# A change to a kernel

A Trainium2 kernel in raw Bass. Each change is traced through the code before it is run; then its result is given, and at the end why.

## The inputs

From the reference program:

~~~python
D_MODEL = 1024
BATCH = 1
SEQ = 256
DEPTH = 2
DEC_BATCH = 1
DEC_SEQ = 256
PAST_LEN = 128
GLA_HEADS = 4
GLA_DK = 64
GLA_DV = 128
GLA_KW = GLA_HEADS * GLA_DK
GLA_WIDTH = GLA_HEADS * GLA_DV
GLA_GATE_RANK = 16
GLA_GATE_TEMP = 16.0
GLA_CHUNK = 64
HY_WIDTH = D_MODEL - GLA_WIDTH
HY_ORDER = 2
HY_DIRS = 2
HY_SHORT = 3
HY_BANDS = 8
HY_EMB = 1 + 2 * HY_BANDS
HY_FFN = 64
HY_N_FILT = HY_ORDER * HY_DIRS * HY_WIDTH
HY_FAST_DECAY = 0.3
HY_SLOW_DECAY = 1.5
HY_DECAY_TARGET = 1e-2
D_FF = -(-8 * D_MODEL // (3 * 256)) * 256
NORM_EPS = 1e-6
IN_SIZES = (GLA_KW, GLA_KW, GLA_WIDTH, GLA_WIDTH, 2 * GLA_GATE_RANK, (HY_ORDER + 1) * HY_WIDTH)
IN_WIDTH = sum(IN_SIZES)
kernel_name = "hybrid_gla_hyena_encoder"
_drawn_inputs = setup_inputs
def setup_inputs(seed: int = 0) -> dict:
    key = jax.random.key(seed)
    keys = jax.random.split(key, 26)
    def nrm(i, shape, scale):
        return scale * jax.random.normal(keys[i], shape, jnp.float32)
    L = DEPTH
    return {
        'x_prompt': nrm(0, (BATCH, SEQ, D_MODEL), 1.0),
        'x_sample': nrm(1, (DEC_BATCH, DEC_SEQ, D_MODEL), 1.0),
        'norm_mix': 1.0 + nrm(2, (L, D_MODEL), 0.02),
        'w_in': nrm(3, (L, D_MODEL, IN_WIDTH), D_MODEL ** -0.5),
        'gla_wg_f': nrm(4, (L, GLA_GATE_RANK, GLA_KW), GLA_GATE_RANK ** -0.5),
        'gla_bg_f': nrm(5, (L, GLA_KW), 0.1),
        'gla_wg_b': nrm(6, (L, GLA_GATE_RANK, GLA_KW), GLA_GATE_RANK ** -0.5),
        'gla_bg_b': nrm(7, (L, GLA_KW), 0.1),
        'gla_norm': 1.0 + nrm(8, (L, GLA_DV), 0.02),
        'hy_conv_w': nrm(9, (L, HY_SHORT, (HY_ORDER + 1) * HY_WIDTH), 0.5),
        'hy_conv_b': nrm(10, (L, (HY_ORDER + 1) * HY_WIDTH), 0.02),
        'hy_w1': nrm(11, (L, HY_EMB, HY_FFN), HY_EMB ** -0.5),
        'hy_b1': nrm(12, (L, HY_FFN), 0.1),
        'hy_freq1': 1.0 + nrm(13, (L, HY_FFN), 0.02),
        'hy_w2': nrm(14, (L, HY_FFN, HY_FFN), HY_FFN ** -0.5),
        'hy_b2': nrm(15, (L, HY_FFN), 0.1),
        'hy_freq2': 1.0 + nrm(16, (L, HY_FFN), 0.02),
        'hy_w3': nrm(17, (L, HY_FFN, HY_N_FILT), 0.01),
        'hy_skip': nrm(18, (L, HY_ORDER, HY_WIDTH), 0.1),
        'hy_norm': 1.0 + nrm(19, (L, HY_WIDTH), 0.02),
        'w_out': nrm(20, (L, D_MODEL, D_MODEL), D_MODEL ** -0.5),
        'norm_ffn': 1.0 + nrm(21, (L, D_MODEL), 0.02),
        'w_gate': nrm(22, (L, D_MODEL, D_FF), D_MODEL ** -0.5),
        'w_up': nrm(23, (L, D_MODEL, D_FF), D_MODEL ** -0.5),
        'w_down': nrm(24, (L, D_FF, D_MODEL), D_FF ** -0.5),
        'norm_final': 1.0 + nrm(25, (D_MODEL,), 0.02),
    }
def setup_inputs(seed=0):
    import zlib
    import numpy as np
    out = dict(_drawn_inputs(seed))
    spreads = {}
    factors = {'gla_bg_f': 3.488,
     'gla_bg_b': 3.5,
     'gla_norm': 5.228,
     'hy_freq1': 3.156,
     'hy_freq2': 2.682,
     'hy_norm': 2.991,
     'norm_ffn': 2.913,
     'norm_final': 2.812}
    for name, (base, spread) in spreads.items():
        noise = np.random.default_rng([zlib.crc32(name.encode()), seed]).standard_normal(out[name].shape)
        drawn = base * np.exp(spread * noise) if base else spread * noise
        out[name] = jnp.asarray(drawn.astype(out[name].dtype))
    for name, factor in factors.items():
        out[name] = (out[name] * factor).astype(out[name].dtype)
    return out
~~~

## The kernel

This version passes the check below. Parts that the changes do not touch are left out, as marked.

~~~python
import math
from contextlib import ExitStack
import numpy as np
import concourse.bass as bass
from concourse import mybir
F32 = mybir.dt.float32
F32R = mybir.dt.float32r
U8 = mybir.dt.uint8
ALU = mybir.AluOpType
ACT = mybir.ActivationFunctionType
P = 128
D_MODEL, SEQ, NSEQ, DEPTH = 1024, 256, 2, 2
TOK = SEQ * NSEQ
HEADS, DK, DV, RANK, TEMP = 4, 64, 128, 16, 16.0
HY, ORDERS = 512, 2
EMB, FFN_HY = 17, 64
# ... lines 17 to 20 left out
CT = HY // P
TT = TOK // P
HALF = D_MODEL // 2
U_GLR = 0
U_OUT = 25
# ... lines 26 to 33 left out
EVACS = [sum(k in ("q", "k", "v", "r") for k, _ in KINDS[:t + 1]) for t in range(U_OUT)]
CONVS = [sum(k in BRANCH for k, _ in KINDS[:t + 1]) for t in range(U_OUT)]
# ... lines 36 to 42 stand in the diff
STEPS = ((0,), (1, 2, 3), (4, 5), (6, 7))
# ... lines 44 to 53 stand in the diff
C_BG = C_GN + 1
C_HN = C_BG + HEADS
C_B1 = C_HN + CT
C_F1 = C_B1 + 1
C_B2 = C_F1 + 1
C_F2 = C_B2 + 1
C_Z = C_F2 + 1
C_MISC = C_Z + HEADS * P
C_W1 = C_MISC
C_W2 = C_W1 + FFN_HY
C_W3 = C_MISC + ORDERS * HY
N_PAR = C_W3 + ORDERS * HY
SKIP_ROW = 64
K_ID = 0
K_FEAT = K_ID + P + P // 2
K_DFT = K_FEAT + SEQ
K_INV = K_DFT + 4 * 2 * P
K_WIN = K_INV + 4 * P
N_CST = K_WIN + 2 * HY
# ... lines 73 to 76 left out
        self.sem, self.per_layer = sem, per_layer
    def at(self, L, n):
        return L * self.per_layer + n
class Steps:
    def __init__(self, sem):
        self.sem, self.n = sem, 0
# ... lines 83 to 85 left out
def build(nc, x_d, units_d, par_d, cst_d, mask_d, gain_d, y_d):
    with ExitStack() as ctx:
        base = (nc.sbuf_base + 63) // 64 * 64
        place = [base]
        def sb(name, cols, dt=F32, at=None):
            size = cols * (1 if dt == U8 else 4)
            off = at
            if at is None:
                off = place[0]
                place[0] += (size + 31) // 32 * 32
            return nc.alloc_sbuf_tensor_at(name, [P, cols], dt, offset=off)
        def sem(name):
            return ctx.enter_context(nc.semaphore(name))
# ... lines 99 to 104 left out
        cst = sb("cst", N_CST)
        mask = sb("mask", 2 * len(MASKED) * P, U8)[:, :].rearrange("p (l d c) -> p l d c", l=len(MASKED), d=2)
        par = sb("par", N_PAR)
        xs_at = place[0]
        xs = sb("xs", 2 * D_MODEL)[:, :].rearrange("p (r d) -> p r d", r=2)
        gain_at = place[0]
        gain = sb("gain", D_MODEL)
# ... lines 112 to 125 left out
        cum = sb("cum", HEADS * TOK)[:, :].rearrange("p (h t) -> p h t", h=HEADS)
        bt = sb("bt", HEADS * TOK)[:, :].rearrange("p (h t) -> p h t", h=HEADS)
# ... lines 128 to 134 left out
        u_at = place[0]
# ... lines 136 to 141 left out
        net_at = u_at + 8 * 4 * TOK
        assert mix + 8 * FT * TOK <= net_at
        ab = [t.rearrange("p (t k) c -> p t k c", t=2) for t in (spec, u[:, 8:12])]
# ... lines 145 to 152 stand in the diff
        silu_r = kf[:, 0]
        rstd = kf[:, 1, 0]
        mg_hi = sb("mg_hi", HEADS * TOK, F32R, at=cum_at)[:, :].rearrange("p (k t) -> p k t", k=HEADS)
        mg_lo = sb("mg_lo", HEADS * TOK, F32R, at=cum_at + 4 * HEADS * TOK)[:, :].rearrange("p (k t) -> p k t", k=HEADS)
# ... lines 157 to 160 left out
        u_seq = u.rearrange("p c (s t) -> p c s t", s=NSEQ)
        ident = cst[:, K_ID:K_ID + P]
        feat = cst[0:EMB, K_FEAT:K_FEAT + SEQ]
        skip_sel = cst[:, K_ID + SKIP_ROW:K_ID + SKIP_ROW + P]
        dft = cst[:, K_DFT:K_INV].rearrange("p (f k c) -> p f k c", f=COMPS, k=2)
        inv = cst[:, K_INV:K_WIN].rearrange("p (f t) -> p f t", f=4)
# ... lines 167 to 176 stand in the diff
        s_hi, s_lo, s_unit = sem("s_hi"), sem("s_lo"), sem("s_unit")
        outp = Signal(sem("s_outp"), TT)
        xres = Signal(sem("s_xres"), 2 * TT)
        xsq = Signal(sem("s_xsq"), 2 * TT)
        xpre = Signal(sem("s_xpre"), TT)
        xrt = Signal(sem("s_xrt"), TT)
        xsd = Signal(sem("s_xsd"), 2 * TT)
        xt = Signal(sem("s_xt"), 2 * TT)
        xhi = Signal(sem("s_xhi"), 2 * TT)
        xlo = Signal(sem("s_xlo"), 2 * TT)
# ... lines 187 to 204 left out
        hidab = Signal(sem("s_hidab"), 1)
        abp = Signal(sem("s_abp"), 8)
        abw = Signal(sem("s_abw"), 8)
        kfp = Signal(sem("s_kfp"), 8)
        kfc = Signal(sem("s_kfc"), 8)
        zp = Signal(sem("s_zp"), 4)
        zabs = Signal(sem("s_zabs"), 4)
        zln = Signal(sem("s_zln"), 4)
        zmin = Signal(sem("s_zmin"), 4)
        scan = Signal(sem("s_scan"), 4)
        btd = Signal(sem("s_btd"), 4)
# ... lines 216 to 226 left out
        vtc = Signal(sem("s_vtc"), 4)
# ... lines 228 to 255 left out
        def _(sp):
            def load_unit(g):
# ... lines 258 to 278 stand in the diff
                        sp.dma_start(par[:, :], par_d[L + 1]).then_inc(s_par, 16)
                    if n == U_DOWN:
                        sp.wait_ge(xsd.sem, xsd.at(2 * L + 2, 0))
                        if L + 1 < DEPTH:
                            sp.wait_ge(abp.sem, abp.at(L + 1, 8))
                        sp.dma_start(gain[:, :], gain_d[2 * L + 2]).then_inc(s_gain, 16)
            for tt in range(TT):
                sp.wait_ge(xsd.sem, xsd.at(2 * DEPTH, 2 * tt + 2))
                sp.dma_start(y_d[tt], x[:, tt]).then_inc(s_y, 16)
            sp.wait_ge(s_y, 16 * TT)
        @block.scalar
        def _(act):
            def hi_unit(g):
# ... lines 292 to 296 left out
                nc.scalar.activation(w_hi[:, g % RING], w_raw[:, g % RAW], ACT.Copy).then_inc(s_hi, 1)
# ... lines 298 to 307 left out
            def x_root(b, tt):
                act.wait_ge(xpre.sem, xpre.at(b, tt + 1))
                act.wait_ge(xsq.sem, xsq.at(b, 2 * tt + 2))
                nc.scalar.activation(rs[:, tt:tt + 1], ss[:, 2 * tt + 1:2 * tt + 2], ACT.Sqrt,
                                     bias=rs[:, TT + tt:TT + tt + 1], scale=1.0 / D_MODEL).then_inc(xrt.sem, 1)
            def x_round(b, tt):
                for n in range(2):
                    act.wait_ge(xt.sem, xt.at(b, 2 * tt + n + 1))
                    nc.scalar.activation(h_hi[:, 4 * n:4 * n + 4, tok(tt)],
                                         ps[:, norm_banks(b)[tt][n], :].rearrange("p (k t) -> p k t", k=4),
                                         ACT.Copy).then_inc(xhi.sem, 1)
            def round_tile(L, n):
                act.wait_ge(normed.sem, normed.at(L, n + 1))
                dst, src = (mg_hi[:, n], silu_r[:, n]) if n < HEADS else (mh_hi[:, n - HEADS], u[:, 8 + n - HEADS])
                nc.scalar.activation(dst, src, ACT.Copy).then_inc(ahi.sem, 1)
            def sine_of(L, n, dst, rows):
                act.wait_ge(turned.sem, turned.at(L, n + 1))
                nc.scalar.activation(dst[0:rows, :], arg[0:rows, :], ACT.Sin).then_inc(sine.sem, 1)
            def filter_copy(L, a, b):
                for n in range(a, b):
                    act.wait_ge(kfp.sem, kfp.at(L, n + 1))
                    nc.scalar.activation(kf[:, n // COMPS, n % COMPS], ps[:, 6 + n % 2, :], ACT.Copy)\
                        .then_inc(kfc.sem, 1)
            def gate_logs(L):
                for h in range(HEADS):
                    act.wait_ge(zp.sem, zp.at(L, h + 1))
                    nc.scalar.activation(zlog[:, h], ps[:, 2 + h, :], ACT.Abs,
                                         bias=par[:, C_BG + h:C_BG + h + 1]).then_inc(zabs.sem, 1)
                for h in range(HEADS):
# ... lines 337 to 347 stand in the diff
                kind, i = KINDS[t]
                if kind == "glr":
                    nc.scalar.activation(glr_t[:, :], b, ACT.Copy).then_inc(glrt.sem, 1)
                elif kind in ("q", "k"):
                    scale, fwd, bwd = (DK ** -0.5, g2, g1) if kind == "q" else (1.0, g1, g2)
                    for n in range(2):
                        h = 2 * i + n
                        rows = slice(DK * n, DK * n + DK)
# ... lines 356 to 358 left out
                elif kind == "v":
                    nc.scalar.activation(u[:, 8 + i], b, ACT.Copy).then_inc(evac.sem, 1)
# ... lines 361 to 364 left out
                else:
                    c = BRANCH[kind] + i
                    if kind == "x2":
                        act.wait_ge(vtp.sem, vtp.at(L, HEADS))
                    nc.scalar.activation(u[:, c], b, ACT.Identity, bias=par[:, C_CB + c:C_CB + c + 1],
                                         scale=par[:, C_CW + 12 + c:C_CW + 13 + c]).then_inc(mid.sem, 1)
# ... lines 371 to 378 left out
            def cross_level(L, h):
# ... lines 380 to 383 left out
                nc.scalar.activation(amat[:, 1, :, 1], ps[:, LC + 1, 0:SEQ].rearrange("p (s i) -> p s i", s=NSEQ),
                                     ACT.Copy).then_inc(cross.sem, 1)
# ... lines 386 to 396 left out
            def v_copy(L, h):
                act.wait_ge(vtp.sem, vtp.at(L, h + 1))
                if h == 0:
                    act.wait_ge(scan.sem, scan.at(L, HEADS))
                nc.scalar.activation(v_tok[:, h].rearrange("p t c -> p (t c)"), ps[:, 6 + h % 2, :],
                                     ACT.Copy).then_inc(vtc.sem, 1)
# ... lines 403 to 407 left out
            def turn_copy(L, i):
                for t in range(2):
                    act.wait_ge(utp.sem, utp.at(L, 2 * i + t + 1))
                    nc.scalar.activation(u_tok[:, t], ps[:, 6 + t, :], ACT.Copy).then_inc(utc.sem, 1)
            def hyena_square(L, s):
                if s == 0:
                    act.wait_ge(gated.sem, gated.at(L, 6))
                    act.wait_ge(ufp.sem, ufp.at(L, 8))
# ... lines 416 to 447 stand in the diff
                        turn_copy(L, T_AT[slot - 1, 1])
                    for h in range(HEADS):
# ... lines 450 to 464 left out
                    if (slot, 0) in V_AT:
                        v_copy(L, V_AT[slot, 0])
# ... lines 467 to 478 stand in the diff
                hi_unit(L * UNITS + U_OUT + 3)
                act.wait_ge(hy_inv.sem, hy_inv.at(L, 1))
# ... lines 481 to 483 left out
                hi_unit(L * UNITS + U_OUT + 4)
# ... lines 485 to 503 left out
                for f in range(FT):
# ... lines 505 to 512 left out
                    nc.scalar.activation(hid_hi[:, f], hid[:, f % 2], ACT.Copy).then_inc(hhi.sem, 1)
                    if L + 1 < DEPTH:
# ... lines 515 to 521 stand in the diff
                x_square(b, 0)
                x_root(b, 0)
                x_square(b, 1)
                x_root(b, 1)
                if L + 1 == DEPTH:
                    for tt in range(2, TT):
# ... lines 528 to 544 left out
        def _(pool):
# ... lines 546 to 558 left out
            def exponents(L, slot):
# ... lines 560 to 563 left out
                if p == 0:
                    pool.wait_ge(btd.sem, btd.at(L, h + 1))
                for l in STEPS[p]:
# ... lines 567 to 570 left out
                    elif l == 4:
                        pool.wait_ge(zp.sem, zp.at(L, HEADS))
# ... lines 573 to 621 left out
        def _(v):
# ... lines 623 to 647 left out
            def x_rest(b, tt, n):
                v.wait_ge(xhi.sem, xhi.at(b, 2 * tt + n + 1))
                nc.vector.tensor_tensor(h_lo[:, 4 * n:4 * n + 4, tok(tt)],
                                        ps[:, norm_banks(b)[tt][n], :].rearrange("p (k t) -> p k t", k=4),
                                        h_hi[:, 4 * n:4 * n + 4, tok(tt)].bitcast(F32),
                                        ALU.subtract).then_inc(xlo.sem, 1)
# ... lines 654 to 670 left out
            def reduce_turn(L, n, rows, bank, b, f):
                t = arg[0:rows, :]
                k = turn[0:rows, :]
                v.wait_ge(net.sem, net.at(L, n + 1))
                if n:
                    v.wait_ge(sine.sem, sine.at(L, n))
                a = dve.next()
                nc.vector.tensor_scalar(t, ps[0:rows, bank, 0:SEQ], par[0:rows, b:b + 1], par[0:rows, f:f + 1],
                                        ALU.add, ALU.mult).then_inc(dve.sem, 1)
                v.wait_ge(dve.sem, a)
                magic = 1.5 * 2.0 ** 23
                a = dve.next()
                nc.vector.tensor_scalar(k, t, 1.0 / (2 * math.pi), magic, ALU.mult, ALU.add).then_inc(dve.sem, 1)
                v.wait_ge(dve.sem, a)
                a = dve.next()
                nc.vector.tensor_scalar(k, k, -magic, None, ALU.add).then_inc(dve.sem, 1)
                v.wait_ge(dve.sem, a)
                for c in TURN_PARTS:
                    a = dve.next()
                    nc.vector.scalar_tensor_tensor(out=t, in0=k, scalar=-c, in1=t, op0=ALU.mult,
                                                   op1=ALU.add).then_inc(dve.sem, 1)
                    v.wait_ge(dve.sem, a)
# ... lines 693 to 714 stand in the diff
                    cols = slice(SEQ * s, SEQ * s + SEQ)
# ... lines 716 to 725 stand in the diff
                    return
                h, p = hp
# ... lines 728 to 755 left out
            def short_conv(L, t):
# ... lines 757 to 763 left out
                nc.vector.scalar_tensor_tensor(out=u_seq[:, c, :, 1:SEQ], in0=b[:, :, 0:SEQ - 1],
                                               scalar=par[:, C_CW + c:C_CW + c + 1], in1=u_seq[:, c, :, 1:SEQ],
                                               op0=ALU.mult, op1=ALU.add).then_inc(dve.sem, 1)
                v.wait_ge(dve.sem, a)
                nc.vector.scalar_tensor_tensor(out=u_seq[:, c, :, 0:SEQ - 1], in0=b[:, :, 1:SEQ],
                                               scalar=par[:, C_CW + 24 + c:C_CW + 25 + c],
                                               in1=u_seq[:, c, :, 0:SEQ - 1],
                                               op0=ALU.mult, op1=ALU.add).then_inc(conv.sem, 1)
            def products(L, n):
# ... lines 773 to 781 left out
                nc.vector.tensor_tensor(spec[:, 2 * d + 1], ui, kr, ALU.mult).then_inc(prd.sem, 1)
            def gating(L, n):
# ... lines 784 to 788 left out
                nc.vector.tensor_tensor(z, ps[:, 6 + b, :].rearrange("p (c e t) -> p c t e", c=2, e=2), z, ALU.mult)\
                    .then_inc(gated.sem, 1)
            def o_sum(L, h):
                v.wait_ge(osq.sem, osq.at(L, h + 1))
                nc.vector.tensor_reduce(oss[:, TT * h:TT * h + TT], ps[:, LA, :].rearrange("p (t c) -> p t c", t=TT),
                                        mybir.AxisListType.X, ALU.add).then_inc(osum.sem, 1)
            def o_gate(L, h):
                v.wait_ge(otp.sem, otp.at(L, h + 1))
# ... lines 797 to 816 stand in the diff
                        short_conv(L, slot - 1)
                    if (slot - 1, 1) in B_AT:
# ... lines 819 to 828 stand in the diff
                    if slot == 21:
                        v.wait_ge(osum.sem, osum.at(L, HEADS))
                        nc.vector.tensor_scalar(oss[:, :], oss[:, :], 1.0 / DV, EPS, ALU.mult, ALU.add)\
                            .then_inc(o_ms.sem, 1)
                    if slot == 22:
# ... lines 834 to 837 left out
                        for h in range(HEADS):
                            nc.vector.tensor_tensor(
                                v_tok[:, h], v_tok[:, h],
                                oss[:, TT * h:TT * h + TT].unsqueeze(2).to_broadcast([P, TT, DV]),
                                ALU.mult).then_inc(osc.sem, 1)
# ... lines 843 to 852 left out
                nc.vector.tensor_scalar(rstd, ps[:, 6, :], 1.0 / HY, EPS, ALU.mult, ALU.add).then_inc(hy_ms.sem, 1)
# ... lines 854 to 856 left out
                for c in range(CT):
                    nc.vector.scalar_tensor_tensor(out=u[:, 8 + c], in0=u[:, 8 + c],
                                                   scalar=par[:, C_HN + c:C_HN + c + 1], in1=rstd,
                                                   op0=ALU.mult, op1=ALU.mult).then_inc(normed.sem, 1)
                norm(2 * L + 1)
                for f in range(FT):
# ... lines 863 to 866 left out
                    nc.vector.tensor_tensor(hid[:, f % 2], ps[:, 3 + 2 * (f % 2), :], sg[:, f % 2], ALU.mult)\
                        .then_inc(hidn.sem, 1)
# ... lines 869 to 883 stand in the diff
            def passes(bank, g, k, act_hi, act_lo, start, stop):
                out = ps[:, bank, :]
# ... lines 886 to 897 left out
            def x_turn(b, tt, release=False):
# ... lines 899 to 906 stand in the diff
                        t.then_inc(xt.sem, 1)
                    elif k == 0 and release:
# ... lines 909 to 939 stand in the diff
                    else:
                        pe.wait_ge(kfc.sem, kfc.at(L, n - 1))
                    for t in range(2):
                        last = nc.tensor.matmul(ps[:, 6 + n % 2, :], dft[:, n % COMPS, t], ab[n // COMPS][:, t, n % 2],
                                                start=t == 0, stop=t == 1)
                    last.then_inc(kfp.sem, 1)
            def low_rank_gates(L):
                for h in range(HEADS):
                    if h == 0:
                        pe.wait_ge(glrt.sem, glrt.at(L, 1))
                    nc.tensor.matmul(ps[:, 2 + h, :], par[:, C_Z + P * h:C_Z + P * h + P], glr_t[:, :],
                                     start=True, stop=True).then_inc(zp.sem, 1)
            def level_step(L, h, p):
                pe.wait_ge(xld.sem, xld.at(L, lvl(h, STEPS[p][-1]) + 1))
# ... lines 954 to 960 stand in the diff
                    for q in range(NSEQ):
                        low, up = slice(SEQ * q, SEQ * q + P), slice(SEQ * q + P, SEQ * q + SEQ)
# ... lines 963 to 989 left out
                for l in (3,) if p == 1 else STEPS[p]:
                    xl = ring[:, lvl(h, l) % FACT]
                    for n in range(TT):
# ... lines 993 to 996 left out
            def turn_v(L, h):
# ... lines 998 to 1004 stand in the diff
                    pe.wait_ge(utc.sem, utc.at(L, 6))
                for n in range(TT):
                    last = nc.tensor.transpose(ps[:, 6 + h % 2, P * n:P * n + P], u[:, 8 + h, tok(n)], ident)
                last.then_inc(vtp.sem, 1)
            def attend(L, h):
                pe.wait_ge(put.sem, put.at(L, 10 * h + 10))
                pe.wait_ge(cross.sem, cross.at(L, h + 1))
                pe.wait_ge(vtc.sem, vtc.at(L, h + 1))
# ... lines 1013 to 1019 left out
            def turn_o(L, h):
                pe.wait_ge(osc.sem, osc.at(L, h + 1))
                for n in range(TT):
                    last = nc.tensor.transpose(ps[:, 2 + h, P * n:P * n + P], v_tok[:, h, n], ident)
                last.then_inc(otp.sem, 1)
            def turn_tokens(L, i):
                o, s = divmod(i, 2)
# ... lines 1027 to 1032 stand in the diff
                if i:
                    pe.wait_ge(prd.sem, prd.at(L, 2 * i))
                for t in range(2):
                    for c in range(CT):
                        last = nc.tensor.transpose(ps[:, 6 + t, P * c:P * c + P],
                                                   u[:, 4 * o + c, SEQ * s + P * t:SEQ * s + P * t + P], ident)
# ... lines 1039 to 1052 left out
            def back(L, n):
# ... lines 1054 to 1057 left out
                if i == 1:
                    pe.wait_ge(vtc.sem, vtc.at(L, HEADS))
# ... lines 1060 to 1073 left out
            def side(L, slot, at):
                if at == 1:
                    hp = step_at(slot - 4)
                    if hp:
                        level_step(L, *hp)
# ... lines 1079 to 1091 stand in the diff
                    turn_tokens(L, T_AT[slot, at])
# ... lines 1093 to 1100 stand in the diff
                    turn_o(L, 3)
                if (slot, at) == (23, 1):
                    if L == 0:
                        pe.wait_ge(s_ones, 1)
                    sum_square(L, 0)
# ... lines 1106 to 1123 stand in the diff
                    pe.wait_ge(s_lo, g + 1)
                    if t >= 2:
# ... lines 1126 to 1128 left out
                        elif kind in BRANCH:
# ... lines 1130 to 1132 left out
                    for k in range(KT):
                        if t == 0 and k % 4 == 0:
                            for tt in range(TT):
                                pe.wait_ge(xlo.sem, xlo.at(2 * L, 2 * tt + k // 4 + 1))
# ... lines 1137 to 1173 left out
                for f in range(FT):
                    for j in range(2):
# ... lines 1176 to 1182 left out
                        for k in range(KT):
                            if f == 0 and j == 0 and k % 4 == 0:
                                for tt in range(TT):
                                    pe.wait_ge(xlo.sem, xlo.at(b, 2 * tt + k // 4 + 1))
                            last = passes(2 + 2 * (f % 2) + j, g, k, h_hi[:, k], h_lo[:, k], k == 0, k == KT - 1)
                        last.then_inc(s_unit, 1)
                    if L + 1 < DEPTH:
                        if f == F_NET1:
                            net_one(L + 1)
# ... lines 1192 to 1200 stand in the diff
                    pe.wait_ge(s_lo, g + 1)
                    pe.wait_ge(hlo.sem, hlo.at(L, f + 1))
                    for tt in range(TT):
                        if f == 0 and tt == 0 and L + 1 < DEPTH:
                            pe.wait_ge(abw.sem, abw.at(L + 1, 8))
# ... lines 1206 to 1232 left out
def constants():
# ... lines 1234 to 1249 left out
    win = np.exp(-pos[:, None] * deltas).reshape(2, P, HY).transpose(1, 0, 2).reshape(P, -1)
    mid = np.zeros((P, SEQ))
    mid[:EMB] = feats.T
    cst = np.concatenate([np.eye(P, P + P // 2), mid, dft, back, win], axis=1).astype(np.float32)
# ... lines 1254 to 1274 left out
def pack_par(a, L):
    par = np.zeros((P, N_PAR), np.float32)
# ... lines 1277 to 1291 left out
        par[rows, C_B2] = a["hy_b2"][L]
        par[rows, C_F2] = a["hy_freq2"][L]
# ... lines 1294 to 1298 left out
def kernel(**inputs):
# ... lines 1300 to 1303 left out
    cst, masks = constants()
# ... lines 1305 to 1321 left out
~~~

## The check

Each version is built for the chip and then run in the instruction-level simulator with its race detector on. The run must end, and the outputs must be finite and agree with the reference within bounds. A version can fail by a data race, a semaphore race, a deadlock, NaN or inf, wrong values, a read of memory that it has not written, or a refusal by the build. The simulator fills memory that was never written with NaN and refuses most reads of bytes that still belong to an earlier tile.

## Change 1, to the kernel above

~~~diff
--- before.py
+++ after.py
@@ -36,7 +36,7 @@
 GROUP = 3
 OUT_BANKS = ((2, 3), (4, 5), (0, 1), (6, 7))
 DOWN_BANKS = ((6, 7), (0, 1), (2, 3), (4, 5))
-START_BANKS = ((2, 3), (4, 5), (2, 3), (4, 5))
+START_BANKS = ((2, 3), (4, 5), (6, 7), (0, 1))
 FREE_BANKS = (0, 1, 6, 7)
 LEVELS = (128, 64, 32, 16, 8, 4, 2, 1)
 MASKED = (16, 8, 4, 2, 1)
@@ -44,10 +44,13 @@
 STEP_OF = (0, 1, 1, 1, 2, 2, 3, 3)
 FACT = 6
 LA, LC = 2, 4
-V_AT = {(6, 0): 0, (11, 1): 1, (16, 0): 2, (17, 0): 3}
+V_AT = {(7, 0): 0, (11, 1): 1, (16, 0): 2, (17, 0): 3}
 T_AT = {(10, 0): 0, (12, 0): 1, (16, 1): 2, (19, 1): 3}
 D_AT = {(10, 1): 0, (11, 0): 1, (15, 0): 2, (15, 1): 3, (18, 1): 4, (19, 0): 5, (21, 0): 6, (21, 1): 7}
 B_AT = {(13, 0): 0, (14, 1): 1, (17, 1): 2, (18, 0): 3, (20, 0): 4, (20, 1): 5, (22, 1): 6, (23, 0): 7}
+W3_AT = {(5, 0): (0, 0), (5, 1): (0, 1), (7, 1): (1, 0), (8, 0): (1, 1)}
+S_AT = ({(6, 0): (0, 2), (6, 1): (2, 4), (8, 1): (4, 6), (9, 0): (6, 8)},
+        {(0, 1): (3, 5), (1, 1): (5, 7), (2, 1): (7, 8)})
 C_CW = 0
 C_CB = C_CW + 3 * 12
 C_GN = C_CB + 12
@@ -145,8 +148,8 @@
         arg = sb("arg", SEQ, at=net_at)
         turn = sb("turn", SEQ, at=net_at + 4 * SEQ)
         hid1 = sb("hid1", SEQ, at=net_at + 8 * SEQ)
-        hid_a = [sb(f"hid_a{L}", SEQ, at=u_at if L == 0 else gain_at) for L in range(DEPTH)]
-        hid_b = [sb(f"hid_b{L}", SEQ, at=(u_at if L == 0 else gain_at) + 4 * SEQ) for L in range(DEPTH)]
+        hid_a = sb("hid_a", SEQ, at=gain_at)
+        hid_b = sb("hid_b", SEQ, at=gain_at + 4 * SEQ)
         glr_t = sb("glr_t", TOK, at=ring_at + 16 * TOK)
         zlog = u[:, 0:HEADS]
         zneg = v_tok.rearrange("p h t c -> p h (t c)")
@@ -167,10 +170,14 @@
         even_odd = ((prod[:, 0], prod[:, 1]), (spec[:, 0], spec[:, 1]))
         win = cst[:, K_WIN:N_CST].rearrange("p (t c) -> p t c", t=2)
         ps = ctx.enter_context(nc.psum_tensor("ps", [P, 8, TOK], F32))
+        def net_bank(L, n):
+            return 6 + n if L == 0 else n
+        def w3_bank(L, n):
+            return 6 + n % 2 if L == 0 else FREE_BANKS[n]
         def norm_banks(b):
             return START_BANKS if b == 0 else OUT_BANKS if b % 2 else DOWN_BANKS
         s_x = [sem(f"s_x{tt}") for tt in range(TT)]
-        s_id, s_win, s_dft, s_inv, s_mask = sem("s_id"), sem("s_win"), sem("s_dft"), sem("s_inv"), sem("s_mask")
+        s_id, s_dft, s_mask = sem("s_id"), sem("s_dft"), sem("s_mask")
         s_ones, s_pre0, s_y = sem("s_ones"), sem("s_pre0"), sem("s_y")
         s_par, s_gain = sem("s_par"), sem("s_gain")
         s_raw = [sem(f"s_raw{j}") for j in range(RAW)]
@@ -258,21 +265,22 @@
                 if g >= RAW:
                     sp.wait_ge(s_lo, g - RAW + 1)
                 sp.dma_start(w_raw[:, g % RAW], units_d[g]).then_inc(s_raw[g % RAW], 16)
-            sp.dma_start(cst[:, 0:K_DFT], cst_d[:, 0:K_DFT]).then_inc(s_id, 16)
-            sp.dma_start(par[:, :], par_d[0]).then_inc(s_par, 16)
-            sp.dma_start(cst[:, K_WIN:N_CST], cst_d[:, K_WIN:N_CST]).then_inc(s_win, 16)
-            sp.dma_start(cst[:, K_DFT:K_INV], cst_d[:, K_DFT:K_INV]).then_inc(s_dft, 16)
-            sp.dma_start(gain[:, :], gain_d[0]).then_inc(s_gain, 16)
             for tt in range(TT):
                 sp.dma_start(x[:, tt], x_d[tt]).then_inc(s_x[tt], 16)
+                if tt == 0:
+                    sp.dma_start(cst[:, 0:K_DFT], cst_d[:, 0:K_DFT]).then_inc(s_id, 16)
+                    sp.dma_start(gain[:, :], gain_d[0]).then_inc(s_gain, 16)
             for L in range(DEPTH):
                 for n in range(UNITS):
                     load_unit(L * UNITS + n)
-                    if L == 0 and n == 2:
+                    if L == 0 and n == 0:
+                        sp.dma_start(par[:, :], par_d[0]).then_inc(s_par, 16)
+                    if L == 0 and n == 1:
                         sp.dma_start(mask_f, mask_d).then_inc(s_mask, 16)
-                        sp.dma_start(cst[:, K_INV:K_WIN], cst_d[:, K_INV:K_WIN]).then_inc(s_inv, 16)
-                    if n == 4:
+                        sp.dma_start(cst[:, K_DFT:N_CST], cst_d[:, K_DFT:N_CST]).then_inc(s_dft, 16)
+                    if n == U_OUT - 3:
                         sp.wait_ge(xsd.sem, xsd.at(2 * L + 1, 0))
+                        sp.wait_ge(abp.sem, abp.at(L, 8))
                         sp.dma_start(gain[:, :], gain_d[2 * L + 1]).then_inc(s_gain, 16)
                     if n == U_FFN + 4 and L + 1 < DEPTH:
                         sp.wait_ge(normed.sem, normed.at(L, 8))
@@ -337,11 +345,14 @@
                     act.wait_ge(zabs.sem, zabs.at(L, h + 1))
                     a = acs.next()
                     nc.scalar.activation(zlog[:, h], zlog[:, h], ACT.Exp, scale=-1.0).then_inc(acs.sem, 1)
-                return a
-            def gate_logs_end(L, a):
                 for h in range(HEADS):
                     act.wait_ge(acs.sem, a - (HEADS - 1 - h))
                     nc.scalar.activation(zlog[:, h], zlog[:, h], ACT.Ln, bias=1.0).then_inc(zln.sem, 1)
+            def shift_sums(L, h):
+                act.wait_ge(scan.sem, scan.at(L, h + 1))
+                b, c = (t[:, h].rearrange("p (s t) -> p s t", s=NSEQ) for t in (bt, cum))
+                nc.scalar.activation(b[0:DK], c[0:DK], ACT.Copy)
+                nc.scalar.activation(b[DK:P, :, 1:SEQ], c[DK:P, :, 0:SEQ - 1], ACT.Copy).then_inc(btd.sem, 1)
             def evacuate(L, t):
                 b = ps[:, t % 2, :]
                 act.wait_ge(s_unit, L * UNITS + t + 1)
@@ -416,32 +427,30 @@
                 else:
                     act.wait_ge(gated.sem, gated.at(L, 8))
                 nc.scalar.activation(sq[:, s], u[:, 8:12, SEQ * s:SEQ * s + SEQ], ACT.Square).then_inc(sqd.sem, 1)
-            act.wait_ge(s_id, 16)
-            sine_of(0, 0, hid1, FFN_HY)
-            sine_of(0, 1, hid_a[0], P)
-            filter_copy(0, 0, 4)
             x_square(0, 0)
             x_root(0, 0)
             x_square(0, 1)
             x_root(0, 1)
-            filter_copy(0, 4, 5)
             x_round(0, 0)
             x_square(0, 2)
             x_root(0, 2)
-            filter_copy(0, 5, 6)
             x_round(0, 1)
             x_square(0, 3)
             x_root(0, 3)
-            filter_copy(0, 6, 7)
             hi_unit(0)
             x_round(0, 2)
-            filter_copy(0, 7, 8)
             x_round(0, 3)
             hi_unit(1)
             for L in range(DEPTH):
                 for slot in range(U_OUT):
+                    if L == 0 and (slot - 1, 1) in S_AT[L]:
+                        filter_copy(L, *S_AT[L][slot - 1, 1])
                     factors(L, slot)
                     hi_unit(L * UNITS + slot + 2)
+                    if L == 0 and slot == 1:
+                        sine_of(L, 0, hid1, FFN_HY)
+                    if L == 0 and slot == 4:
+                        sine_of(L, 1, hid_a, P)
                     if (slot - 1, 1) in V_AT:
                         v_copy(L, V_AT[slot - 1, 1])
                     if (slot - 1, 1) in T_AT:
@@ -467,12 +476,16 @@
                     if (slot, 0) in T_AT:
                         turn_copy(L, T_AT[slot, 0])
                     if slot == 1:
-                        a = gate_logs(L)
+                        gate_logs(L)
+                    if slot in (2, 3):
+                        shift_sums(L, 2 * (slot - 2))
+                    if L == 0 and (slot, 0) in S_AT[L]:
+                        filter_copy(L, *S_AT[L][slot, 0])
                     evacuate(L, slot)
-                    if L and slot < 3:
-                        filter_copy(L, (3, 5, 7)[slot], (5, 7, 8)[slot])
-                    if slot == 1:
-                        gate_logs_end(L, a)
+                    if slot in (2, 3):
+                        shift_sums(L, 2 * (slot - 2) + 1)
+                    if L and (slot, 1) in S_AT[L]:
+                        filter_copy(L, *S_AT[L][slot, 1])
                 round_tile(L, 2)
                 round_tile(L, 3)
                 hi_unit(L * UNITS + U_OUT + 2)
@@ -515,7 +528,7 @@
                         if f == F_NET1 + 1:
                             sine_of(L + 1, 0, hid1, FFN_HY)
                         if f == F_NET2 + 1:
-                            sine_of(L + 1, 1, hid_a[L + 1], P)
+                            sine_of(L + 1, 1, hid_a, P)
                 for f in range(FT - 2):
                     hi_unit(L * UNITS + U_DOWN + f + 2)
                 b, nxt = 2 * L + 2, L * UNITS + UNITS
@@ -693,22 +706,25 @@
                 nc.vector.tensor_scalar(t, t, PI_BELOW, -PI_BELOW, ALU.min, ALU.max).then_inc(turned.sem, 1)
             def hidden_pair(L):
                 v.wait_ge(sine.sem, sine.at(L, 2))
-                nc.vector.tensor_copy(hid_b[L][0:FFN_HY, :], hid_a[L][0:FFN_HY, :])
+                nc.vector.tensor_copy(hid_b[0:FFN_HY, :], hid_a[0:FFN_HY, :])
                 a = dve.next()
-                nc.vector.tensor_scalar(hid_b[L][FFN_HY:P, :], hid_a[L][FFN_HY:P, :], -1.0, None, ALU.mult)\
+                nc.vector.tensor_scalar(hid_b[FFN_HY:P, :], hid_a[FFN_HY:P, :], -1.0, None, ALU.mult)\
                     .then_inc(dve.sem, 1)
                 v.wait_ge(dve.sem, a)
-                nc.vector.memset(hid_a[L][FFN_HY:P, 0:1], 0.0).then_inc(hidab.sem, 1)
-            def window(L, o):
-                for n in range(4):
-                    t, k = divmod(n, 2)
+                nc.vector.memset(hid_a[FFN_HY:P, 0:1], 0.0).then_inc(hidab.sem, 1)
+            def window(L, o, t):
+                for k in range(2):
+                    n = 2 * t + k
                     v.wait_ge(abp.sem, abp.at(L, 4 * o + n + 1))
-                    nc.vector.tensor_tensor(ab[o][:, t, k], ps[:, FREE_BANKS[n], :], win[:, t], ALU.mult)\
+                    nc.vector.tensor_tensor(ab[o][:, t, k], ps[:, w3_bank(L, n), :], win[:, t], ALU.mult)\
                         .then_inc(abw.sem, 1)
+            def gate_parts(L):
+                for h in range(HEADS):
+                    v.wait_ge(zabs.sem, zabs.at(L, h + 1))
+                    nc.vector.tensor_scalar(zneg[:, h], ps[:, 2 + h, :], par[:, C_BG + h:C_BG + h + 1], 0.0,
+                                            ALU.add, ALU.min).then_inc(zmin.sem, 1)
+                nc.vector.memset(bt.rearrange("p h (s t) -> p (h s) t", s=NSEQ)[DK:P, :, 0:1], 0.0)
             def gate_sums(L, h):
-                v.wait_ge(zabs.sem, zabs.at(L, h + 1))
-                nc.vector.tensor_scalar(zneg[:, h], ps[:, 2 + h, :], par[:, C_BG + h:C_BG + h + 1], 0.0,
-                                        ALU.add, ALU.min).then_inc(zmin.sem, 1)
                 v.wait_ge(zln.sem, zln.at(L, h + 1))
                 v.wait_ge(zmin.sem, zmin.at(L, h + 1))
                 for s in range(NSEQ):
@@ -716,10 +732,6 @@
                     last = nc.vector.tensor_tensor_scan(cum[:, h, cols], zneg[:, h, cols], zlog[:, h, cols],
                                                         0.0, ALU.add, ALU.subtract)
                 last.then_inc(scan.sem, 1)
-                v.wait_ge(scan.sem, scan.at(L, h + 1))
-                b, c = (t[:, h].rearrange("p (s t) -> p s t", s=NSEQ) for t in (bt, cum))
-                nc.vector.tensor_copy(b[0:DK], c[0:DK])
-                nc.vector.tensor_copy(b[DK:P, :, 1:SEQ], c[DK:P, :, 0:SEQ - 1]).then_inc(btd.sem, 1)
             def scaled(L, slot):
                 hp = step_at(slot - 4)
                 if not hp:
@@ -797,20 +809,17 @@
                 v.wait_ge(evac.sem, evac.at(L, EVACS[U_OUT - HEADS + h]))
                 nc.vector.scalar_tensor_tensor(out=silu_r[:, h], in0=ps[:, 2 + h, :], scalar=par[:, C_GN:C_GN + 1],
                                                in1=silu_r[:, h], op0=ALU.mult, op1=ALU.mult).then_inc(normed.sem, 1)
-            v.wait_ge(s_id, 16)
-            v.wait_ge(s_par, 16)
-            reduce_turn(0, 0, FFN_HY, 0, C_B1, C_F1)
-            reduce_turn(0, 1, P, 1, C_B2, C_F2)
-            hidden_pair(0)
-            v.wait_ge(s_win, 16)
-            window(0, 0)
-            window(0, 1)
             norm(0)
             v.wait_ge(s_mask, 16)
             nc.vector.tensor_copy(mask.rearrange("p l d c -> p (l d c)"), mask_f).then_inc(s_pre0, 1)
             v.wait_ge(s_pre0, 1)
+            v.wait_ge(s_par, 16)
             for L in range(DEPTH):
                 for slot in range(U_OUT):
+                    if L == 0 and slot == 0:
+                        reduce_turn(L, 0, FFN_HY, net_bank(L, 0), C_B1, C_F1)
+                    if L == 0 and (slot - 1, 1) in W3_AT:
+                        window(L, *W3_AT[slot - 1, 1])
                     if (slot - 1, 1) in D_AT:
                         products(L, D_AT[slot - 1, 1])
                     if slot:
@@ -819,10 +828,19 @@
                         gating(L, B_AT[slot - 1, 1])
                     scaled(L, slot)
                     put_levels(L, slot)
+                    if slot == 1:
+                        gate_parts(L)
                     if slot == 2:
-                        nc.vector.memset(bt.rearrange("p h (s t) -> p (h s) t", s=NSEQ)[DK:P, :, 0:1], 0.0)
                         for h in range(HEADS):
                             gate_sums(L, h)
+                        if L == 0:
+                            reduce_turn(L, 1, P, net_bank(L, 1), C_B2, C_F2)
+                    if L == 0 and slot == 4:
+                        hidden_pair(L)
+                    if L == 0 and (slot, 0) in W3_AT:
+                        if slot == 5:
+                            v.wait_ge(s_dft, 16)
+                        window(L, *W3_AT[slot, 0])
                     for h in range(HEADS):
                         if slot == 4 * h + 9:
                             o_sum(L, h)
@@ -869,15 +887,17 @@
                     if L + 1 < DEPTH:
                         if f == F_NET1:
                             v.wait_ge(s_par, 16 * (L + 2))
-                            reduce_turn(L + 1, 0, FFN_HY, 0, C_B1, C_F1)
+                            reduce_turn(L + 1, 0, FFN_HY, net_bank(L + 1, 0), C_B1, C_F1)
                         if f == F_NET2:
-                            reduce_turn(L + 1, 1, P, 1, C_B2, C_F2)
+                            reduce_turn(L + 1, 1, P, net_bank(L + 1, 1), C_B2, C_F2)
                         if f == F_NET2 + 1:
                             hidden_pair(L + 1)
                         if f == F_W3A:
-                            window(L + 1, 0)
+                            window(L + 1, 0, 0)
+                            window(L + 1, 0, 1)
                         if f == F_W3B:
-                            window(L + 1, 1)
+                            window(L + 1, 1, 0)
+                            window(L + 1, 1, 1)
                 norm(2 * L + 2)
         @block.tensor
         def _(pe):
@@ -899,8 +919,6 @@
                 for k in range(KT):
                     if k % 4 == 0:
                         pe.wait_ge(xsd.sem, xsd.at(b, 2 * tt + k // 4 + 1))
-                        if b == 0 and tt >= 2:
-                            pe.wait_ge(xlo.sem, xlo.at(b, 2 * (tt - 2) + k // 4 + 1))
                     t = nc.tensor.transpose(ps[:, norm_banks(b)[tt][k // 4], P * (k % 4):P * (k % 4) + P],
                                             xs[:, tt % 2, P * k:P * k + P], ident)
                     if k % 4 == 3:
@@ -909,31 +927,35 @@
                         t.then_inc(s_unit, 1)
             def net_one(L):
                 pe.wait_ge(s_par, 16 * (L + 1))
-                nc.tensor.matmul(ps[0:FFN_HY, 0, 0:SEQ], par[0:EMB, C_W1:C_W1 + FFN_HY], feat, start=True,
+                nc.tensor.matmul(ps[0:FFN_HY, net_bank(L, 0), 0:SEQ], par[0:EMB, C_W1:C_W1 + FFN_HY], feat, start=True,
                                  stop=True).then_inc(net.sem, 1)
             def net_two(L):
                 pe.wait_ge(sine.sem, sine.at(L, 1))
-                nc.tensor.matmul(ps[:, 1, 0:SEQ], par[0:FFN_HY, C_W2:C_W2 + P], hid1[0:FFN_HY, :],
+                nc.tensor.matmul(ps[:, net_bank(L, 1), 0:SEQ], par[0:FFN_HY, C_W2:C_W2 + P], hid1[0:FFN_HY, :],
                                  start=True, stop=True).then_inc(net.sem, 1)
-            def filters(L, o):
+            def filters(L, o, t):
                 w3 = par[:, C_W3 + o * HY:C_W3 + (o + 1) * HY]
                 skip = par[:, C_MISC + o * HY:C_MISC + (o + 1) * HY]
-                for n in range(4):
-                    t, k = divmod(n, 2)
-                    if o:
+                for k in range(2):
+                    n = 2 * t + k
+                    if L == 0 and t:
+                        pe.wait_ge(abw.sem, abw.at(L, 4 * o + k + 1))
+                    elif L == 0 and o:
+                        pe.wait_ge(kfc.sem, kfc.at(L, 4))
+                        pe.wait_ge(vtc.sem, vtc.at(L, 1))
+                    elif o:
                         pe.wait_ge(abw.sem, abw.at(L, n + 1))
                     elif n == 0:
                         pe.wait_ge(hidab.sem, hidab.at(L, 1))
-                    h = (hid_a[L], hid_b[L])[k][:, t * P:(t + 1) * P]
-                    last = nc.tensor.matmul(ps[:, FREE_BANKS[n], :], h, w3, start=True, stop=n != 0)
+                    h = (hid_a, hid_b)[k][:, t * P:(t + 1) * P]
+                    last = nc.tensor.matmul(ps[:, w3_bank(L, n), :], h, w3, start=True, stop=n != 0)
                     if n == 0:
-                        last = nc.tensor.matmul(ps[:, FREE_BANKS[0], :], skip_sel, skip, start=False, stop=True)
+                        last = nc.tensor.matmul(ps[:, w3_bank(L, n), :], skip_sel, skip, start=False, stop=True)
                     last.then_inc(abp.sem, 1)
             def filter_spectra(L, a, b):
                 for n in range(a, b):
-                    if n == 0:
-                        pe.wait_ge(s_dft, 16)
-                        pe.wait_ge(abw.sem, abw.at(L, 8))
+                    if n % 4 == 0:
+                        pe.wait_ge(abw.sem, abw.at(L, 4 + n if L == 0 else 8))
                     if n < 2:
                         if L:
                             pe.wait_ge(xlo.sem, xlo.at(2 * L, n + 1))
@@ -954,7 +976,7 @@
                 ways = [slice(DK * way, DK * way + DK) for way in range(2)]
                 if p == 0:
                     if h == 0:
-                        pe.wait_ge(scan.sem, scan.at(L, HEADS))
+                        pe.wait_ge(zmin.sem, zmin.at(L, HEADS))
                     else:
                         pe.wait_ge(put.sem, put.at(L, 10 * h))
                     xl = ring[:, lvl(h, 0) % FACT]
@@ -998,7 +1020,7 @@
                 t = KINDS.index(("v", h))
                 pe.wait_ge(evac.sem, evac.at(L, EVACS[t]))
                 if h == 0:
-                    pe.wait_ge(kfc.sem, kfc.at(L, 8))
+                    pe.wait_ge(kfc.sem, kfc.at(L, 8 if L else 4))
                 if h in (1, 2):
                     pe.wait_ge(prd.sem, prd.at(L, 2 * h))
                 if h == 3:
@@ -1027,6 +1049,7 @@
                 if i < 2:
                     pe.wait_ge(conv.sem, conv.at(L, CT))
                     pe.wait_ge(vtc.sem, vtc.at(L, i + 1))
+                    pe.wait_ge(kfc.sem, kfc.at(L, 8))
                 else:
                     pe.wait_ge(gated.sem, gated.at(L, 2 * s + 2))
                     pe.wait_ge(vtc.sem, vtc.at(L, HEADS if s else 3))
@@ -1079,13 +1102,19 @@
                     for h in range(HEADS):
                         if slot == 4 * h + 8:
                             attend(L, h)
-                    if L and slot < 3:
-                        filter_spectra(L, (3, 5, 7)[slot], (5, 7, 8)[slot])
                     if slot == 22:
                         turn_o(L, 0)
                         turn_o(L, 1)
                 elif slot == 1:
                     low_rank_gates(L)
+                if L == 0 and (slot, at) == (0, 0):
+                    net_one(L)
+                if L == 0 and (slot, at) == (1, 1):
+                    net_two(L)
+                if L == 0 and (slot, at) in W3_AT:
+                    filters(L, *W3_AT[slot, at])
+                if (slot, at) in S_AT[L]:
+                    filter_spectra(L, *S_AT[L][slot, at])
                 if (slot, at) in V_AT:
                     turn_v(L, V_AT[slot, at])
                 if (slot, at) in T_AT:
@@ -1093,8 +1122,6 @@
                 if (slot, at) in D_AT:
                     spectrum(L, D_AT[slot, at])
                 if (slot, at) in B_AT:
-                    if L == 0 and B_AT[slot, at] == 0:
-                        pe.wait_ge(s_inv, 16)
                     back(L, B_AT[slot, at])
                 if (slot, at) == (23, 0):
                     turn_o(L, 2)
@@ -1106,18 +1133,8 @@
                 if (slot, at) == (24, 0):
                     sum_square(L, 1)
             pe.wait_ge(s_id, 16)
-            net_one(0)
-            net_two(0)
-            filters(0, 0)
-            filters(0, 1)
-            filter_spectra(0, 0, 5)
-            x_turn(0, 0)
-            filter_spectra(0, 5, 6)
-            x_turn(0, 1)
-            filter_spectra(0, 6, 7)
-            x_turn(0, 2)
-            filter_spectra(0, 7, 8)
-            x_turn(0, 3)
+            for tt in range(TT):
+                x_turn(0, tt)
             for L in range(DEPTH):
                 for t in range(U_OUT):
                     g = L * UNITS + t
@@ -1192,9 +1209,11 @@
                         if f == F_NET2:
                             net_two(L + 1)
                         if f == F_W3A:
-                            filters(L + 1, 0)
+                            filters(L + 1, 0, 0)
+                            filters(L + 1, 0, 1)
                         if f == F_W3B:
-                            filters(L + 1, 1)
+                            filters(L + 1, 1, 0)
+                            filters(L + 1, 1, 1)
                 b = 2 * L + 2
                 for f in range(FT - GROUP):
                     g = L * UNITS + U_DOWN + f
~~~

### Trace

1. Hunks in order.
   - START_BANKS becomes ((2,3),(4,5),(6,7),(0,1)).
   - V_AT moves head 0 from (6,0) to (7,0). W3_AT and S_AT are new.
   - hid_a and hid_b become single tensors at gain_at.
   - net_bank and w3_bank are new; s_win and s_inv go.
   - SP: x, cst, gain, par, mask and DFT loads are reordered. The gain reload moves to n == U_OUT - 3 = 22 with an added abp wait.
   - ACT: gate_logs is merged, shift_sums is new, the preamble filter copies move into slots.
   - DVE: window takes t, gate_parts is split off, bt copies leave, the layer-0 network moves into slots.
   - PE: x_turn loses a wait; filters and filter_spectra get new waits; level_step p == 0 waits on zmin; turn_v and turn_tokens waits change; the side() order changes.

2. START_BANKS. Tile tt=2 now writes banks 6,7 and tt=3 banks 0,1. Four tiles use eight distinct banks, so the removed xlo wait for tt >= 2 guarded a reuse that no longer exists. Unit 0 writes bank 0 (t % 2) after the `xlo.at(2 * L, 2 * tt + k // 4 + 1)` waits for all tt. At k=0 the largest is 7, at k=4 it is 8. Bank 0 is tile 3's n=0 half, whose xlo is number 7, so bank 0 is free at k=0. Unit 1 in bank 1 follows xlo 8. This closes.

3. net_one(0) in side (0,0) writes bank 6, columns 0:256. Tile 2's banks 6,7 were read by x_round(0,2) and x_rest(0,2); xlo 5,6 were waited for by unit 0 if side(0,0) follows or interleaves with unit 0. Where side is called is left out. If it runs within unit 0 after k=0, xlo 7 has been met, and Signal counts are in DVE order, so xlo 5 has passed. Bank 7 comes with net_two at (1,1), later. This closes on the printed waits.

4. The network on layer 0. ACT `sine_of(0,0)` sits at slot 1 and waits turned 1; DVE reduce_turn(0) at slot 0 waits net 1 from PE (0,0). net_two at PE (1,1) waits sine 1. ACT slot 1 reaches sine before evacuate(1), after hi_unit(3). DVE's reduce_turn(1) in slot 2 follows gate_sums, which need zln from ACT slot 1's gate_logs. ACT's sine_of(1) is at slot 4 and needs turned 2. PE gate work in low_rank_gates is at slot 1, at=0, before net_two. No cycle.

5. arg, turn and hid1 overlap at net_at = u_at + 8*4*TOK, that is u[:, 8]. hid1 is at net_at + 2048 bytes, which is u[:, 9]. arg and turn fill u[:, 8] (2048 bytes). Which unit writes u[:, 8]? `nc.scalar.activation(u[:, 8 + i], b)` for kind v writes it. V_AT puts turn_v(0) at (7,0), so v0 is evacuated at about slot 6 or before. hid1 is read by net_two at (1,1), and arg is read by the sine at slot 4 on ACT itself. The kinds list is left out. turn_v moved from (6,0) to (7,0), consistent with v0 being late.

6. zlog = u[:, 0:4]; q, k evacuations go elsewhere (g1, g2), as before. v_tok holds zneg, whose last readers are the scans; v_copy waits scan 4.

7. hid_a at gain_at. Gain is 4096 bytes: hid_a 1024 + hid_b 1024, inside it. Layer 0: gain 0 is read by norm(0), earlier in DVE order; sine_of(0,1) on ACT waits turned 2, which follows norm(0) on DVE. Next, the gain reload at n=22 waits abp(0,8), so all filters matmuls that read hid have completed, and DVE's hid writes precede hidab. For L=1, abp(1,8) already holds by the earlier layer's end, and the U_DOWN reload also waits on it. SP at n=22 of layer 0 waits abp 8, produced at PE side (8,0); load_unit(22) needs only s_lo of 22-RAW. No hang. norm(1) waits s_gain, later. The reads of hid_a by window? None.

8. Is hid_a rows 64:128 written by sine_of(…, P) with all 128 rows? Yes, C_W2:C_W2+P. C_W2 = C_W1+64, and columns to C_W2+128 lie within par. Unchanged.

9. filters on layer 0. w3_bank(0,n) = 6 + n%2. Call (0,0): n=0 waits hidab 1; writes bank 6, and bank 7 for k=1. Bank 7 was read by reduce_turn(1), before hidab. Call (0,1): t=1 waits abw(0,k+1), 1 then 2. Call (1,0) at (7,1): waits kfc 4 and vtc 1. Call (1,1) at (8,0): waits abw 4+k+1 = 5, 6. The DVE window order is slot 5 (0,0), slot 6 start (0,1), slot 8 (1,0) start and (1,1) later; matches PE.

10. spectra on layer 0: S_AT[0] (6,0): n=0,1; n=0 waits abw(0,4). Bank 6 was last read by window n=2, closed by abw 4. For L == 0 and n < 2 the printed guard is only `if L:`. n=2,3 wait kfc n-1. turn_v(0) at (7,0) waits kfc 4, uses bank 6; v_copy(0) on ACT at slot 8 start (V_AT (7,0) is inside slot 7). filters(1,0) at (7,1) waits vtc 1. ACT does v_copy in slot 7 before evacuate(7), needing scan 4. At (8,1), n=4 waits abw 8; banks 6,7 free. n=4,5 use `kfc.at(L, n - 1)`: 3, 4, met.

11. Could ACT deadlock? ACT slot 6 runs filter_copy(0,2) before evacuate(6); PE (6,0) needs abw 4, from DVE slot 6 start, whose window(0,1) follows PE (5,1). DVE short_conv(slot-1=5) comes after it. DVE window(0,0) at slot 5 waits abp 1,2 from PE (5,0), which needs hidab from DVE slot 4. Fine. ACT slot 9 start: filter_copy(4,6) for (8,1), DVE window(1,1) in slot 8. DVE slot 8 must reach window before scaled/put waits that depend on PE after (8,0); put_levels at slot 8 precedes it, and attend runs in side 0. PE (8,1) waits abw 8, earlier than slot 9. Fine. x_turn's T_AT 0 at (10,0) waits kfc 8, whose (9,0) copy is in ACT slot 9. Fine.

12. ab[1] = u[:, 8:12] and spec. ab[0] is spec. Window(0,·) writes spec at slots 5,6 and window(1,·) writes u[:, 8:12] at slots 8! ab[1] shares u8–u11 with the v units, so a v1 evacuated before slot 8 would be destroyed. KINDS is left out, but its constraints are printed. The 25 units are one glr, 2 q, 2 k, 4 v, 4 r (the last four, by `EVACS[U_OUT - HEADS + h]`) and 12 branch units. turn_tokens(0) at (10,0) waits `conv.at(L, CT)` = 4, so four branch units are in slots up to 9. With glr, q and k taking 0–4, and v0 needed by turn_v(0), slots 5–9 are full. v1 therefore lands at 10 or later, and ACT has issued filter_copy to 8 by slot 9, each copy following its kfp. For v0 in u8, filters(1,0) waits vtc 1 before abp 5 lets window(1,0) write. This closes.

13. The gate change. Banks 2–5 are read by ACT (zabs), then DVE gate_parts, which waits zabs(h+1); no collision. level_step now waits zmin 4, the last read of those banks. The memset of bt column 0 has no increment, but scans follow it on DVE, shift_sums waits scan, and Pool waits btd. Both engines are strict FIFO, as the Trainium skill's PSUM page states. ACT writes only columns 1 on, so bytes are disjoint from the memset. Factors at ACT slot 2 precede shift_sums; their offset is left out.

14. Removed waits. s_win, s_dft and s_inv merge into one 16 on s_dft. DVE waits it at slot 5; PE's dft read follows abw 4, inv follows later abw and kfc. The par bias on ACT follows zp, which follows PE's s_par wait. The ACT and DVE s_id waits guard no remaining cst read there.

15. Weighing. Every moved buffer and bank has a closing wait. The riskiest new access is window(1,·) over u8–u11 in slot 8, closed by `pe.wait_ge(vtc.sem, vtc.at(L, 1))` and the unit count. What remains is spec's placement during slots 5–6, in left-out lines. The forecast is a pass.

Verdict before the run: it passes the check (chance of passing: 77 in 100).

### Result

The version passed the check.

## Why change 1 passed

A near version failed with a data race:

~~~text
PsumBankConflict: PSUM bank conflict (core 0): Activation READ(ps) and the earlier DVE READ(ps) both use PSUM bank 2, partitions 0-31, and nothing orders them: the earlier instruction is DVE instruction #33 and engine Activation is only synchronized with DVE instructions through #32.
[cut]
~~~

From that version to this one:

~~~diff
--- before.py
+++ after.py
@@ -721,5 +721,5 @@
             def gate_parts(L):
                 for h in range(HEADS):
-                    v.wait_ge(zp.sem, zp.at(L, h + 1))
+                    v.wait_ge(zabs.sem, zabs.at(L, h + 1))
                     nc.vector.tensor_scalar(zneg[:, h], ps[:, 2 + h, :], par[:, C_BG + h:C_BG + h + 1], 0.0,
                                             ALU.add, ALU.min).then_inc(zmin.sem, 1)
@@ -977,5 +977,4 @@
                 if p == 0:
                     if h == 0:
-                        pe.wait_ge(zabs.sem, zabs.at(L, HEADS))
                         pe.wait_ge(zmin.sem, zmin.at(L, HEADS))
                     else:
~~~

The easiest place to break is the split of the gate code. `gate_logs` on ScalarE reads bank `2 + h` with `ACT.Abs`. `gate_parts` on VectorE reads the same bank for the `ALU.min` term. Both results depend only on the matmul that raises `zp`.

The passing version holds them apart with `v.wait_ge(zabs.sem, zabs.at(L, h + 1))`: VectorE reads bank `2 + h` only after ScalarE's read of it has completed. Before the change, the same wait stood in `gate_sums`.

The near version waited on `zp` there instead, so both reads could run at once. Its message names PSUM bank 2, an Activation READ and a DVE READ, with nothing ordering them. Likely the pair is the h = 0 reads; the message gives DVE instruction #33 but no source line.

With the order Abs, then min, `zmin` also implies `zabs`. `level_step` may therefore wait on `zmin.at(L, HEADS)` alone before PE reuses banks from `LA` and `LC`; in the near version it had both waits.

The deciding rule comes from the message and the Trainium skill's PSUM page: two engines must not access one bank and quadrant together, two reads included. The page reports status 1004 and mostly wrong data for colliding readers. The near version on a chip is not run.

The trace in hindsight. The forecast was right. Step 13 decided it: it found the ScalarE read, the VectorE read behind `zabs`, and `zmin` 4 as the last read of banks 2 to 5. Step 15 ranked another access as riskiest.

False words:
- Step 10, "v_copy(0) on ACT at slot 8 start": it is in slot 7, through `(slot, 0) in V_AT`.
- Step 11, "attend runs in side 0": in `side` the `attend` call stands under `if at == 1:`, so it runs in side 1.
- Step 11, "x_turn's T_AT 0": `T_AT` drives `turn_tokens`.
- Step 12, "ab[1] = u[:, 8:12] and spec": `ab[1]` is `u[:, 8:12]` only.
- Step 13, "ACT writes only columns 1 on": rows `0:DK` are copied from column 0; the memset touches only rows `DK:P`.

Steps 3, 5, 12, 13 and 15 lean on left-out lines: the call place of `side`, `KINDS`, the factors, the place of `spec`. The pass settles these doubts for the simulator only.

To carry over. When a change splits or moves code in which ScalarE and VectorE both read one PSUM bank, check that one engine's read waits on the other's completion, since waiting only on the producing matmul leaves the two reads unordered. Then check that the semaphore guarding the bank's reuse implies both reads.
